# A change to a kernel

A Trainium2 kernel in raw Bass. Each change is traced through the code before it is run; then its result is given, and at the end why.

## The inputs

From the reference program:

~~~python
D_MODEL = 1024
BATCH = 1
SEQ = 512
DEPTH = 1
H_A = 8
DQK_A = D_MODEL // 16
DV_A = D_MODEL // 8
QK_A = H_A * DQK_A
V_A = H_A * DV_A
CHUNK = 64
CONV_K = 4
H_B = 8
HD_B = D_MODEL // 8
W_B = H_B * HD_B
QBLK = 128
D_FF = 4 * D_MODEL
EPS = 1e-6
IN_SIZES = (QK_A, QK_A, V_A, V_A, H_A, H_A, W_B, W_B, W_B, D_MODEL, D_MODEL)
IN_COLS = sum(IN_SIZES)
MLA_HEADS = 8
MLA_Q_RANK = 256
MLA_KV_RANK = 128
MLA_NOPE_DIM = 64
MLA_ROPE_DIM = 32
MLA_QK_DIM = MLA_NOPE_DIM + MLA_ROPE_DIM
MLA_V_DIM = 64
MLA_WIDTH = MLA_HEADS * MLA_V_DIM
DSA_HEADS = 8
DSA_KV_HEADS = 2
DSA_HEAD_DIM = 64
DSA_WIDTH = DSA_HEADS * DSA_HEAD_DIM
DSA_ROT_DIM = DSA_HEAD_DIM // 4
IDX_HEADS = 8
IDX_DIM = 32
IDX_ROT_DIM = IDX_DIM // 4
INDEX_TOPK_MAX = 256
ROPE_THETA = 500000.0
Q_BLOCK = 128
NORM_EPS = 1e-6
D_IN = sum(IN_SPLITS)
_drawn_inputs = setup_inputs
def setup_inputs(seed=0):
    out = dict(first_inputs(seed))
    for name, value in second_inputs(seed + 1).items():
        if name != "x":
            out[name + "_2"] = value
    return out
def setup_inputs(seed=0):
    import zlib
    import numpy as np
    out = dict(_drawn_inputs(seed))
    spreads = {}
    factors = {'b_gate': 8.0,
     'sb_q_norm_g': 3.314,
     'sb_k_norm_g': 3.095,
     'norm_gain_2': 8.0,
     'b_merge_2': 41.744,
     'mla_q_norm_2': 8.0,
     'mla_kv_norm_2': 8.0,
     'mla_q_gain_2': 8.0,
     'mla_k_gain_2': 8.0,
     'dsa_q_gain_2': 8.0,
     'dsa_k_gain_2': 8.0}
    for name, (base, spread) in spreads.items():
        noise = np.random.default_rng([zlib.crc32(name.encode()), seed]).standard_normal(out[name].shape)
        drawn = base * np.exp(spread * noise) if base else spread * noise
        out[name] = __import__('jax').numpy.asarray(drawn.astype(out[name].dtype))
    for name, factor in factors.items():
        out[name] = (out[name] * factor).astype(out[name].dtype)
    return out
~~~

## The kernel

This version passes the check below. Parts that the changes do not touch are left out, as marked.

~~~python
from contextlib import ExitStack
import numpy as np
import concourse.bass as bass
from concourse import mybir
F32 = mybir.dt.float32
F32R = mybir.dt.float32r
ALU = mybir.AluOpType
ACT = mybir.ActivationFunctionType
AX = mybir.AxisListType
P = 128
SEQ = 512
TB = SEQ // P
DM = 1024
KT = DM // P
HEADS = 8
FF = 4096
CHUNKS = FF // DM
EPS = 1e-6
DQK_A = 64
HD_B = 128
NEG = -1.0e30
G_GATES = 0
G_HEADS = 1
G_OUT = G_HEADS + 2 * HEADS
G_MLP = G_OUT + 2
G_END1 = G_MLP + 4 * CHUNKS
T_HEADS = 2
T_OUT = T_HEADS + 8 * HEADS
T_MLP = T_OUT + 8
T_END1 = T_MLP + 16 * CHUNKS
TRI = {0: 0, 1: 512, 3: 896, 2: 1024}
TRI_COLS = 1280
QK_M = 96
NOPE = 64
D_D = 64
KV_D = 2
IDX_D = 32
N_FREQ = 28
TAKEN = -3.0e38
PI = float(np.pi)
TWO_PI_HI = 6.28125
TWO_PI_LO = 2 * PI - TWO_PI_HI
ROUND = 1.5 * 2.0 ** 23
G_C = G_END1
G_K = G_C + 1
G_U = G_K + 1
G_Q = G_U + 1
G_L = G_Q + 1
G_BR = G_L + 8
G_FIN = G_BR + 2
N_GROUPS = G_FIN + 2
T_C = T_END1
T_K = T_C + 4
T_U = T_K + 4
N_U = tuple(T_U + i for i in (0, 4, 9, 14))
N_Q = tuple(T_U + i for i in (8, 13, 18, 19))
T_L = T_U + 20
T_BR = T_L + 24
T_FIN = T_BR + 16
T_END = T_FIN + 8
SIN_MAX = 3.1415925
def program(nc, x_in, wall, gains, head_par, sb_gains, b_if, *rest):
    *block2_in, out = rest
    with ExitStack() as ctx:
        def sb(name, shape, dt=F32):
            return ctx.enter_context(nc.sbuf_tensor(name, shape, dt))
        class Signals(dict):
            def __missing__(self, name):
                self[name] = ctx.enter_context(nc.semaphore(name))
                return self[name]
        S = Signals()
        K = 1024
# ... lines 73 to 99 left out
        def at(name, offset, shape, dt=F32):
            return nc.alloc_sbuf_tensor_at(name, shape, dt, offset=base + int(offset))
# ... lines 102 to 112 left out
        (q_b, k_b, sq_q, sq_k, conv, silu, k_a, v_bT, v_aT, v_b, gate_o, gate_a, gate_b) = [
            at(n, (61 + 2 * i) * K, [P, SEQ]) for i, n in enumerate(names)]
# ... lines 115 to 185 left out
        x2_d = nc.dram_tensor("x2", [SEQ, DM], F32, kind="Internal").ap()
        gates_d = nc.dram_tensor("gates", [3 * KT, P, SEQ], F32, kind="Internal").ap()
        o_d = nc.dram_tensor("heads_out", [KT, P, SEQ], F32, kind="Internal").ap()
        def bcast(ap, shape):
            return ap.broadcast_to(shape)
# ... lines 191 to 193 left out
        def q_pair(j):
            return q_b3[:, :, 2 * j:2 * j + 2]
        LOW = {3: 0, 2: 512, 0: 896, 1: 1024}
        TOPB = {1: 1024, 2: 512, 3: 0}
        proj = ctx.enter_context(nc.psum_tensor("proj", [P, 2, 512], F32))
        pa = ctx.enter_context(nc.psum_tensor("pa", [P, 3 * 512], F32))
        pm = ctx.enter_context(nc.psum_tensor("pm", [P, 3 * 512], F32))
        rows_d = nc.dram_tensor("gate_rows", [HEADS, SEQ], F32, kind="Internal").ap()
        by_tok = pm[:, 0:1024].rearrange("p (b n) -> p b n", b=2)[:, :, 0:2 * (P + 1)].rearrange("p b (q n) -> p b q n", q=2)
        block = ctx.enter_context(nc.Block())
        def tiles_by(g):
            return 2 + 4 * g
        def load_half(g, half, first=False):
            if not first:
                nc.sync.wait_ge(S["w_lo_done"], 2 * g + half - 1)
            nc.sync.dma_start(w_raw[:, half], wall[bass.ds(g, 1), :, 4 * half:4 * half + 4, :]
                              .rearrange("a p k n -> p (a k) n")).then_inc(S[f"w_landed{half}"], 16)
        def split_hi(g, slot, half, first=False, used=None):
            nc.scalar.wait_ge(S[f"w_landed{half}"], 16 * g)
            if not first:
                nc.scalar.wait_ge(S["tile_made"], tiles_by(g - 2) if used is None else used)
            nc.scalar.activation(w_hi[:, slot, 4 * half:4 * half + 4, :], w_raw[:, half], ACT.Copy)\
                .then_inc(S["w_hi_done"], 1)
        def split_lo(g, slot, half):
            nc.vector.wait_ge(S[f"w_landed{half}"], 16 * g)
            nc.vector.wait_ge(S["w_hi_done"], 2 * g + half + 1)
            nc.vector.tensor_tensor(w_lo[:, slot, 4 * half:4 * half + 4, :], w_raw[:, half],
                                    w_hi[:, slot, 4 * half:4 * half + 4, :], ALU.subtract)\
                .then_inc(S["w_lo_done"], 1)
        def project(g, slot, n, bank, j, tokens=False, act=None, kts=KT, k0=0, first=False, ready=None,
                    last=None, cols=512):
            a_hi, a_lo = act or (h_hi, h_lo)
            if not first:
                nc.tensor.wait_ge(S["tile_free"], n - 1)
            c = slice(j * P, (j + 1) * P)
            for k in range(kts):
                if k == 0:
                    nc.tensor.wait_ge(S["w_lo_done"], 2 * g + 1 + k0 // 4)
                elif k + k0 == 4:
                    nc.tensor.wait_ge(S["w_lo_done"], 2 * g + 2)
                if ready:
                    nc.tensor.wait_ge(S[ready[0]], ready[1] + k + 1)
                if last and k == kts - 1:
                    nc.tensor.wait_ge(S[last[0]], last[1])
                for q, (w, a) in enumerate(((w_hi, a_hi), (w_hi, a_lo), (w_lo, a_hi))):
                    if tokens:
                        lhsT, rhs = a[:, k, c], w[:, slot, k0 + k, 0:cols]
                    else:
                        lhsT, rhs = w[:, slot, k0 + k, c], a[:, k, :]
                    mm = nc.tensor.matmul(proj[:, bank, 0:cols if tokens else 512], lhsT, rhs, start=(k == 0 and q == 0),
                                          stop=(k == kts - 1 and q == 2))
            return mm
        def made(mm):
            mm.then_inc(S["tile_made"], 1)
        def norm_bank(k):
            if k < 2:
                return proj[:, k]
            return (pa, pm)[(k - 2) // 3][:, 512 * ((k - 2) % 3):512 * ((k - 2) % 3 + 1)]
        def norm_rstd(r, t):
            nc.scalar.activation(xs[:, t], x_res[:, t], ACT.Square, accum_out=ss[:, r, t:t + 1])\
                .then_inc(S["norm_ss"], 1)
            nc.scalar.wait_ge(S["norm_ss"], TB * r + t + 1)
            nc.scalar.activation(lnv[:, r, t:t + 1], ss[:, r, t:t + 1], ACT.Ln, bias=eps[:, 0:1], scale=1.0 / DM)\
                .then_inc(S["norm_ln"], 1)
            nc.scalar.wait_ge(S["norm_ln"], TB * r + t + 1)
            nc.scalar.activation(rstd[:, r, t:t + 1], lnv[:, r, t:t + 1], ACT.Exp, scale=-0.5).then_inc(S["norm_rstd"], 1)
        def norm_hi(r, k):
            nc.scalar.wait_ge(S["norm_turned"], KT * r + k + 1)
            nc.scalar.activation(h_hi[:, k], norm_bank(k), ACT.Copy, scale=gain[:, KT * r + k:KT * r + k + 1])\
                .then_inc(S["norm_hi"], 1)
        def norm_scale(r, t):
            nc.vector.wait_ge(S["norm_rstd"], TB * r + t + 1)
            nc.vector.tensor_scalar(xs[:, t], x_res[:, t], rstd[:, r, t:t + 1], None, ALU.mult)\
                .then_inc(S["norm_scaled"], 1)
        def norm_lo(r, k):
            nc.vector.wait_ge(S["norm_hi"], KT * r + k + 1)
            nc.vector.scalar_tensor_tensor(h_lo[:, k], norm_bank(k), gain[:, KT * r + k:KT * r + k + 1],
                                           h_hi[:, k], ALU.mult, ALU.subtract).then_inc(S["norm_lo"], 1)
        def norm_pe(r, tiles_before):
            if tiles_before:
                nc.tensor.wait_ge(S["tile_free"], tiles_before)
            for t in range(TB):
                nc.tensor.wait_ge(S["norm_scaled"], TB * r + t + 1)
                for k in range(KT):
                    mm = nc.tensor.transpose(norm_bank(k)[:, t * P:(t + 1) * P], xs[:, t, k * P:(k + 1) * P], ident[:, :])
                    if t == TB - 1:
                        mm.then_inc(S["norm_turned"], 1)
# ... lines 281 to 283 left out
        ANGLES = [
# ... lines 285 to 297 left out
        def _(sp_):
            nc.sync.wait_ge(S["x_first2"], 16)
            for half in (0, 1):
                ks = slice(4 * half, 4 * half + 4)
                nc.sync.dma_start(wg_raw[:, ks], wall[G_GATES, :, ks, 0:P]).then_inc(S["wg_landed"], 16)
            load_half(1, 0, first=True)
            load_half(1, 1, first=True)
            for i, name in enumerate(("o_stored", "gates_stored0", "gates_stored1")):
                nc.sync.dma_start(tick[:, 24 + 3 * i:27 + 3 * i], block2_in[3][:, 0:3]).then_inc(S[name], 16)
# ... lines 307 to 316 left out
        @block.gpsimd
        def _(pool):
            gp = nc.gpsimd
            gp.memset(eps[:, 0:1], EPS).then_inc(S["consts"], 1)
            gp.memset(ident[:, :], 0.0).then_inc(S["c0"], 1)
            gp.memset(ones[:, :], 1.0).then_inc(S["c0"], 1)
            gp.wait_ge(S["c0"], 2)
            gp.affine_select(out=ident[:, :], in_=ident[:, :], compare_op=ALU.not_equal, fill=1.0, base=0,
                             pattern=[[-1, P]], channel_multiplier=1).then_inc(S["consts"], 1)
            for dst, src in ((gain, gains), (bif, b_if), (hp, head_par), (sbg, sb_gains), (c_gain, c_gains),
                             (merge_bias, b_merge)):
                gp.dma_start(dst[:], src).then_inc(S["par_landed"], 16)
            gp.memset(one_row[:, :], 1.0).then_inc(S["consts"], 1)
            gp.memset(eps[:, 1:2], EPS * QK_M).then_inc(S["consts"], 1)
            gp.memset(eps[:, 2:3], EPS * D_D).then_inc(S["consts"], 1)
            gp.memset(v_a[:, :, P:P + 1], 1.0).then_inc(S["consts"], 1)
            gp.tensor_copy(ones_r[:, :], ones[:, :]).then_inc(S["consts"], 1)
            gp.wait_ge(S["rows_ready"], 1)
            gp.dma_start(rows_d, g_out[:, 0, :]).then_inc(S["rows_stored"], 16)
            gp.wait_ge(S["rows_stored"], 16)
            for h in range(HEADS):
                if h:
                    gp.wait_ge(S["head_done"], h + 1)
                gp.dma_start(bc[:, :], rows_d[bass.ds(h, 1)].broadcast_to([P, SEQ])).then_inc(S["bc_landed"], 16)
                gp.wait_ge(S["silu_done"], h + 1)
                gp.dma_start(k_a[0:DQK_A, :], silu[DQK_A:P, :]).then_inc(S["ka_landed"], 16)
                gp.wait_ge(S["z_sb"], 2 * h + 2)
                for buf, fill, name in ((keep, 1.0, "keep_masked"), (beta, 0.0, "beta_masked")):
                    for i in range(TB):
                        d = buf[:, LOW[i] + P * i:LOW[i] + P * (i + 1)]
                        gp.affine_select(out=d, in_=d, compare_op=ALU.is_gt, fill=fill, base=0,
                                         pattern=[[-1, P]], channel_multiplier=1).then_inc(S[name], 1)
                gp.wait_ge(S["p_done"], h + 1)
                for i in range(TB):
                    d = decay[:, TRI[i]:TRI[i] + P]
                    gp.affine_select(out=d, in_=d, compare_op=ALU.is_ge, fill=0.0, base=0,
                                     pattern=[[1, P]], channel_multiplier=-1).then_inc(S["p_masked"], 1)
            x_tiles = x_in.rearrange("(t p) d -> p t d", p=P)
            gp.wait_ge(S["a_done"], HEADS)
            for t in (0, 1):
                gp.dma_start(x_res[:, t], x_tiles[:, t]).then_inc(S[f"x_again{t}"], 16)
            gp.wait_ge(S["pv_b_made"], HEADS)
            for t in (2, 3):
                gp.dma_start(x_res[:, t], x_tiles[:, t]).then_inc(S["x_again2"], 16)
            gp.wait_ge(S["head_done"], HEADS + 1)
            for dst, src in ((pos_i, positions), (freqs, inv_freq.broadcast_to([P, N_FREQ])),
                             (rope_g, wide_gains.broadcast_to([P, 96]))):
                gp.dma_start(dst[:], src).then_inc(S["par_landed"], 16)
            gp.wait_ge(S["tile_free"], T_END1)
            gp.dma_start(x2_d.rearrange("(t p) d -> p t d", p=P), x_res[:, :, :]).then_inc(S["x2_stored"], 16)
# ... lines 367 to 394 left out
        def _(act):
# ... lines 396 to 401 left out
            for t in range(TB):
                if t % 2:
                    a.wait_ge(S["sq_dve"], t // 2 + 1)
                else:
                    a.wait_ge(S[f"x_first{t}"], 16)
                    a.activation(xs[:, t], x_res[:, t], ACT.Square, accum_out=ss[:, 0, t:t + 1])\
                        .then_inc(S["norm_ss"], 1 if t == 0 else TB - 1)
                    a.wait_ge(S["norm_ss"], 1 if t == 0 else TB)
                a.activation(lnv[:, 0, t:t + 1], ss[:, 0, t:t + 1], ACT.Ln, bias=eps[:, 0:1], scale=1.0 / DM)\
                    .then_inc(S["norm_ln"], 1)
# ... lines 412 to 416 left out
            for k in range(KT):
                norm_hi(0, k)
            split_hi(1, 1, 0, first=True)
            split_hi(1, 1, 1, first=True)
            a.wait_ge(S["tile_made"], 2)
            a.activation(g_i[:, :], proj[0:HEADS, 1], ACT.Identity, bias=bif[:, 0:1]).then_inc(S["tile_free"], 1)
# ... lines 423 to 431 left out
            with a.Fori(0, HEADS) as h:
# ... lines 433 to 461 left out
                a.activation(v_aT[:, :], proj[:, 0], ACT.Copy).then_inc(S["tile_free"], 1)
                a.activation(silu[:, :], conv[:, :], ACT.Sigmoid).then_inc(S["silu_sig"], 1)
                a.preload_act_table_set("natural_log_exp_and_others")
                split_hi(ga + 2, 1, 1)
# ... lines 466 to 528 left out
            def evac(n, dst, src=None, wait=None):
                a.wait_ge(S["tile_made"], n + 1)
                a.activation(dst, proj[:, n % 2, 0:512] if src is None else src, ACT.Copy).then_inc(S["tile_free"], 1)
            def split(g):
                for hf in (0, 1):
                    split_hi(g, g % 2, hf)
            def root(n, summed, r, bias):
                a.wait_ge(S["c_summed"], summed)
                a.activation(r, r, ACT.Ln, bias=bias).then_inc(S["c_ln"], 1)
                a.wait_ge(S["c_ln"], n)
                a.activation(r, r, ACT.Exp, scale=-0.5).then_inc(S["c_root"], 1)
            def latent_squares(t):
                a.wait_ge(S["rope"], 4 * (4 + t))
                a.wait_ge(S["tile_free"], N_U[t] + 4)
                a.activation(sq_qa[:, :], q_a2[:, t], ACT.Square).then_inc(S["c_squared"], 1)
                a.activation(sq_ka[:, :].rearrange("p (h d) -> p h d", h=HEADS), k_a3[:, t, :, 0:NOPE], ACT.Square)\
                    .then_inc(S["c_squared"], 1)
            def latent_root(t):
                root(TB + t + 1, 3 * t + 3, qk_ss[:, t], eps[:, 1:2])
            def latent_evac(t):
                n = N_U[t]
                a.wait_ge(S["tile_free"], n)
                for q, dst in enumerate((q_a2[:, t, 0:512], q_a2[:, t, 512:768], k_a3[:, t, :, 0:NOPE], v_a2[:, t])):
                    src = proj[:, (n + q) % 2, 0:256 if q == 1 else 512]
                    if q == 2:
                        src = src.rearrange("p (h d) -> p h d", h=HEADS)
                    a.wait_ge(S["tile_made"], n + q + 1)
                    a.activation(dst, src, ACT.Copy).then_inc(S["tile_free"], 1)
            def evac_k(t):
                n = T_K + t
                a.wait_ge(S["tile_made"], n + 1)
                a.activation(kv_b2[:, :, t], proj[:, n % 2, 0:256].rearrange("p (w d) -> p w d", w=2), ACT.Copy)
                a.activation(t_k[:, t], proj[:, n % 2, 256:512], ACT.Copy).then_inc(S["tile_free"], 1)
            def idx_rel(h):
                a.wait_ge(S["idx_made"], h + 1)
                if h >= 2:
                    a.wait_ge(S["idx_sum"], 4 * (h - 1))
                a.activation(rel[h % 2][:, :], (pm if h % 2 else pa)[:, 0:TRI_COLS], ACT.Relu).then_inc(S["idx_relu"], 1)
            split(G_K)
            for t in range(TB):
# ... lines 569 to 619 left out
            def sparse_square(j, x):
                a.wait_ge(S["tile_free"], T_L)
                a.activation(sq_b[j if j == "k" else min(j, 1)][:, :, :].rearrange("p t (h d) -> p t h d", h=2), x, ACT.Square)\
                    .then_inc(S["c_squared"], 1)
            def sparse_root(j):
                if j == "k":
                    r = kb_ss[:, :, :].rearrange("p t h -> p (t h)")
                    a.wait_ge(S["c_summed"], 14)
                    a.activation(r, r, ACT.Ln, bias=eps[:, 0:1], scale=1.0 / D_D).then_inc(S["c_ln"], 1)
                    a.wait_ge(S["c_ln"], 10)
                    a.activation(r, r, ACT.Exp, scale=-0.5).then_inc(S["c_root"], 1)
                else:
                    root(9 + j + (j > 0), 13 + j + (j > 0), qb_ss[:, j].rearrange("p t h -> p (t h)"), eps[:, 2:3])
            def latent_turns(u, B):
                X = (pa, pm)[u]
                a.wait_ge(S[f"qk_turned{u}"], B + 1)
                a.activation(qT[u][0:QK_M, :], X[0:QK_M, 0:512], ACT.Copy, scale=c_gain[0:QK_M, 3:4]).then_inc(S[f"qk_sb{u}"], 1)
                a.activation(kT[u][0:QK_M, :], X[0:QK_M, 512:1024], ACT.Copy, scale=c_gain[0:QK_M, 4:5])\
                    .then_inc(S[f"qk_sb{u}"], 1)
            def sparse_q(B):
                a.wait_ge(S["qk_turned0"], B + 1)
                a.activation(qT[0][:, :], pm[:, 1024:1536], ACT.Copy, scale=c_gain[:, 5:6]).then_inc(S["qk_sb0"], 1)
            def sparse_k():
                a.wait_ge(S["qk_turned1"], 5)
                for i in range(KV_D):
                    a.activation(kT[i][:, :], pm[:, 512 * i:512 * (i + 1)], ACT.Copy, scale=c_gain[:, 6:7])\
                        .then_inc(S["qk_sb1"], 1)
            def head_exp(u, B):
                a.wait_ge(S[f"nmax{u}"], B + 1)
                for i in range(TB):
                    x = p_sb[u][:, LOW[i]:LOW[i] + P * (i + 1)]
                    a.activation(x, x, ACT.Exp, bias=mx[:, u, i:i + 1], accum_out=row_sum[:, u, i:i + 1])\
                        .then_inc(S[f"p_exp{u}"], 1)
            def head_pT(u, B):
                X = (pa, pm)[u]
                a.wait_ge(S[f"p_turned{u}"], B + 1)
                a.activation(pT[u][:, :], X[:, 0:TRI_COLS], ACT.Copy).then_inc(S[f"pT_sb{u}"], 1)
            def head_out(B, o):
                a.wait_ge(S["pv"], B + 1)
                a.activation(o, pa[:, 0:512], ACT.Copy).then_inc(S["o_sb"], 1)
            def gate_sigmoid(i):
                a.wait_ge(S["o_times_g"], i + 1)
                a.activation(g_all[:, i], g_all[:, i], ACT.Sigmoid).then_inc(S["g_sig"], 1)
            def gated_hi(i):
                a.wait_ge(S["o_gated"], i + 1)
                a.activation(og_hi[:, i], o_all[:, i], ACT.Copy).then_inc(S["oh_hi"], 1)
            def gate(c, s, i):
                n = T_L + 6 * c + 3 * s + i
                q = (s + i) % 2
                a.wait_ge(S["tile_made"], n + 1)
                a.wait_ge(S[f"gates_stored{q}"], 16 * (3 * c + (3 * s + i) // 2) + 16)
                a.activation(gate_st[:, q], proj[:, q], ACT.Copy).then_inc(S["tile_free"], 1)
                a.wait_ge(S["tile_free"], n + 1)
                a.dma_start(gates_d[bass.ds(n - T_L, 1)].rearrange("a p n -> p (a n)"), gate_st[:, q])\
                    .then_inc(S[f"gates_stored{q}"], 16)
# ... lines 675 to 727 left out
            def merge_gates(js):
                for j in js:
                    a.wait_ge(S["m_landed0" if j < 5 else "m_landed1" if j < 10 else "m_landed2"], 16)
                    a.activation(m_all[:, j], m_all[:, j], ACT.Sigmoid, bias=merge_bias[:, j:j + 1]).then_inc(S["m_sig"], 1)
            merge_gates((0, 1))
# ... lines 733 to 749 left out
        def _(dve):
# ... lines 751 to 754 left out
            def square_sum(t):
                v.wait_ge(S[f"x_first{t}"], 16)
                v.tensor_tensor_reduce(xs[:, t], x_res[:, t], x_res[:, t], 1.0, 0.0, ALU.mult, ALU.add, ss[:, 0, t:t + 1])\
                    .then_inc(S["sq_dve"], 1)
# ... lines 759 to 788 left out
            for i, dst in enumerate((a_col, e_col)):
                v.tensor_copy(dst[:, :, :], pm[:, TB * HEADS * i:TB * HEADS * (i + 1)].rearrange("p (t h) -> p t h", h=HEADS))\
                    .then_inc(S["a_col"], 1)
            v.wait_ge(S["a_col"], 2)
            with v.Fori(0, HEADS) as h:
# ... lines 794 to 799 left out
                split_lo(ga + 1, 0, 0)
                for j, sq in enumerate((sq_q, sq_k)):
                    v.wait_ge(S["tile_free"], T_HEADS + 8 * h + j + 1)
                    v.tensor_tensor(sq_lo[:, j], sq[:, :], sq_hi[:, j], ALU.subtract).then_inc(S["sq_lo"], 1)
                split_lo(ga + 1, 0, 1)
                for j, (raw, r) in enumerate(((q_b, sq_q), (k_b, sq_k))):
                    v.wait_ge(S["rms_b"], 2 * h + j + 1)
                    v.scalar_tensor_tensor(raw[:, :], raw[:, :], sbg[:, j:j + 1], r[:, :], ALU.mult, ALU.mult)\
                        .then_inc(S["qk_normed"], 1)
                v.wait_ge(S["par_head"], 3 * h + 3)
                v.wait_ge(S["pad_zero"], h + 2)
                v.wait_ge(S["tile_free"], T_HEADS + 8 * h + 3)
                v.tensor_scalar(conv[:, :], qk_pad[:, 0:SEQ], par[:, 0:1], None, ALU.mult).then_inc(S["conv"], 1)
                for j in range(1, 4):
                    v.wait_ge(S["conv"], 4 * h + j)
                    v.scalar_tensor_tensor(conv[:, :], qk_pad[:, j:j + SEQ], par[:, j:j + 1], conv[:, :],
                                           ALU.mult, ALU.add).then_inc(S["conv"], 1)
                split_lo(ga + 2, 1, 0)
                v.wait_ge(S["bc_landed"], 16 * h + 16)
                for i in range(TB):
                    v.tensor_scalar(decay[:, TRI[i]:TRI[i] + SEQ - P * i], bc[:, P * i:], col[:, i:i + 1], 0.0,
                                    ALU.add, ALU.min).then_inc(S["arg_a"], 1)
                v.wait_ge(S["silu_sig"], h + 1)
                v.tensor_tensor(silu[:, :], silu[:, :], conv[:, :], ALU.mult).then_inc(S["silu_done"], 1)
                v.wait_ge(S["keep_masked"], 4 * h + 4)
                for i in (3, 2, 1, 0):
                    n = P * (i + 1)
                    x, o = keep[:, LOW[i]:LOW[i] + n], kept[:, LOW[i]:LOW[i] + n]
                    v.tensor_tensor_scan(o[:, ::-1], x[:, ::-1], ones[:, 0:1].broadcast_to([P, n]), 1.0, ALU.mult, ALU.mult)\
                        .then_inc(S["kept"], 1)
                v.wait_ge(S["beta_masked"], 4 * h + 4)
                v.wait_ge(S["kept"], 4 * h + 4)
                v.tensor_tensor(beta[:, 0:TRI_COLS - 1], beta[:, 0:TRI_COLS - 1], kept[:, 1:TRI_COLS], ALU.mult)\
                    .then_inc(S["a_done"], 1)
                split_lo(ga + 2, 1, 1)
                v.wait_ge(S["s_made"], h + 1)
                v.wait_ge(S["decay_exp"], h + 1)
                v.scalar_tensor_tensor(decay[:, :], pm[:, 0:TRI_COLS], DQK_A ** -0.5, decay[:, :], ALU.mult, ALU.mult)\
                    .then_inc(S["p_done"], 1)
                v.wait_ge(S["num_sq"], 4 * h + 4)
                for i, (sign, least) in enumerate(((-1.0, floor[:, :]), (1.0, tok[:, 0]))):
                    if i:
                        v.wait_ge(S["den_dve"], 3 * h + 1)
                    v.scalar_tensor_tensor(tok[:, 0].rearrange("p (b q) -> p b q", b=2), by_tok[:, :, :, P], sign,
                                           least.rearrange("p (b q) -> p b q", b=2), ALU.mult, ALU.max)\
                        .then_inc(S["den_dve"], 1)
                v.wait_ge(S["den_dve"], 3 * h + 2)
                v.scalar_tensor_tensor(tok[:, 1], tok[:, 0], EPS * P, tok[:, 0], ALU.mult, ALU.mult).then_inc(S["den_dve"], 1)
                v.wait_ge(S["den_dve"], 3 * h + 3)
# ... lines 849 to 854 left out
                v.wait_ge(S["gate_sig"], 2 * h + 1)
                v.scalar_tensor_tensor(scl[:, :], pm[:, 1024:1536], par[:, 4:5], gate_o[:, :], ALU.mult, ALU.mult)\
                    .then_inc(S["y"], 1)
                v.wait_ge(S["gate_sig"], 2 * h + 2)
# ... lines 859 to 872 left out
            for g in range(G_OUT, G_MLP):
                split_lo(g + 1, (g + 1) % 2, 0)
                for t in range(TB):
                    n = T_OUT + 4 * (g - G_OUT) + t
                    v.wait_ge(S[f"x_again{min(t, 2)}"], 16 if t < 2 else 32)
                    v.wait_ge(S["tile_free"], n)
                    v.wait_ge(S["tile_made"], n + 1)
# ... lines 880 to 935 left out
            def rope(x, T, h, half, tab_c, tab_s, scratch):
                x1, x2 = x[:, :, :, 0:half], x[:, :, :, half:2 * half]
                A_, B_ = [b[:, 0:T * h * 2 * half].rearrange("p (t h d) -> p t h d", t=T, h=h) for b in scratch]
                def tab(b, i0, i1):
                    return b[:, :, None, i0:i1].broadcast_to([P, T, h, i1 - i0])
# ... lines 941 to 950 left out
            def split(g):
                for hf in (0, 1):
                    split_lo(g, g % 2, hf)
            def latent_sums(t):
                v.wait_ge(S["c_squared"], TB + 2 * t + 1)
                v.tensor_reduce(qk_ss[:, t, 0:HEADS], sq_qa[:, :].rearrange("p (h d) -> p h d", d=QK_M), AX.X, ALU.add)\
                    .then_inc(S["c_summed"], 1)
                v.wait_ge(S["c_squared"], TB + 2 * t + 2)
                v.tensor_reduce(qk_ss[:, t, HEADS:], sq_ka[:, :].rearrange("p (h d) -> p h d", d=NOPE), AX.X, ALU.add)\
                    .then_inc(S["c_summed"], 1)
                v.wait_ge(S["c_summed"], 3 * t + 2)
                v.tensor_scalar(qk_ss[:, t, HEADS:], qk_ss[:, t, HEADS:], c_ss[:, t, 2:3], None, ALU.add)\
                    .then_inc(S["c_summed"], 1)
            def latent_rope(t):
                v.wait_ge(S["c_summed"], 3 * t + 3)
                rope(q_a3[:, t:t + 1, :, NOPE:QK_M], 1, HEADS, 16, mq_c[:, t:t + 1], mq_s[:, t:t + 1], scratch)
            def latent_keys(t):
                v.wait_ge(S["c_root"], TB + t + 1)
                r = qk_ss[:, t, HEADS:, None]
                v.tensor_tensor(k_a3[:, t, :, 0:NOPE], k_a3[:, t, :, 0:NOPE], r.broadcast_to([P, HEADS, NOPE]), ALU.mult)\
                    .then_inc(S["ka_done"], 1)
                v.tensor_tensor(k_a3[:, t, :, NOPE:QK_M], t_c[:, t, None, 384:416].broadcast_to([P, HEADS, 32]),
                                r.broadcast_to([P, HEADS, 32]), ALU.mult).then_inc(S["ka_done"], 1)
            def idx_add(h):
                v.wait_ge(S["idx_relu"], h + 1)
                if h:
                    v.wait_ge(S["idx_sum"], 4 * h)
                for i in range(TB):
                    c = slice(LOW[i], LOW[i] + P * (i + 1))
                    v.scalar_tensor_tensor(idx[:, c], rel[h % 2][:, c], w_idx[:, i, h:h + 1],
                                           idx[:, c] if h else causal[:, 384 - P * i:512], ALU.mult, ALU.add)\
                        .then_inc(S["idx_sum"], 1)
            split(G_K)
            for t in range(TB):
                v.wait_ge(S["c_root"], t + 1)
                for m, c in enumerate((slice(0, 256), slice(256, 384))):
                    v.tensor_scalar(t_c[:, t, c], t_c[:, t, c], c_ss[:, t, m:m + 1], None, ALU.mult).then_inc(S["c_scaled"], 1)
            rope(t_c[:, :, 384:416].rearrange("p t (h d) -> p t h d", h=1), TB, 1, 16, mk_c, mk_s, scratch)
# ... lines 989 to 995 left out
            for m in range(3):
                v.wait_ge(S["c_hi"], m + 1)
                dst, hi = (cq_lo[:, m], cq_hi[:, m]) if m < 2 else (ckv_lo[:, 0], ckv_hi[:, 0])
                v.scalar_tensor_tensor(dst, pa[:, 512 * m:512 * (m + 1)], c_gain[:, m:m + 1], hi, ALU.mult, ALU.subtract)\
                    .then_inc(S["c_lo"], 1)
# ... lines 1001 to 1032 left out
            def sparse_sums(n, j, dst):
                v.wait_ge(S["c_squared"], n)
                v.tensor_reduce(dst, sq_b[j][:, :, :].rearrange("p t (h d) -> p t h d", h=2), AX.X, ALU.add)\
                    .then_inc(S["c_summed"], 1)
            def sparse_rope(j):
                v.wait_ge(S["c_summed"], 13 + j + (j > 0))
                rope(q_pair(j)[:, :, :, 0:16], TB, 2, 8, dq_c, dq_s, rope_s[min(j, 1)])
            def sparse_keys():
                v.wait_ge(S["c_root"], 10)
                v.tensor_tensor(k_b3, k_b3, kb_ss[:, :, :, None].broadcast_to([P, TB, KV_D, D_D]), ALU.mult)\
                    .then_inc(S["kb_scaled"], 1)
                v.wait_ge(S["kb_scaled"], 1)
                v.wait_ge(S["c_summed"], 14)
                rope(k_b3[:, :, :, 0:16], TB, KV_D, 8, dk_c, dk_s, rope_s["k"])
            holds = [0]
            def held(value, name):
                v.wait_ge(S[name], value)
                v.memset(tick[:, holds[0]:holds[0] + 1], 0.0)
                holds[0] = (holds[0] + 1) % 24
            def head_max(u, B, mask, scale):
                X = (pa, pm)[u]
                held(B + 1, f"scores{u}")
                for i in range(TB):
                    c = slice(LOW[i], LOW[i] + P * (i + 1))
                    v.tensor_tensor_reduce(p_sb[u][:, c], X[:, c], mask(i), scale(i), -3.0e38, ALU.add, ALU.max,
                                           mx[:, u, i:i + 1]).then_inc(S[f"smax{u}"], 1)
                v.wait_ge(S[f"smax{u}"], 4 * B + 4)
                v.tensor_scalar(mx[:, u, :], mx[:, u, :], -1.0, None, ALU.mult).then_inc(S[f"nmax{u}"], 1)
            def head_norm(u, B):
                v.wait_ge(S[f"p_exp{u}"], 4 * B + 4)
                v.reciprocal(row_sum[:, u, :], row_sum[:, u, :]).then_inc(S[f"rden{u}"], 1)
                v.wait_ge(S[f"rden{u}"], B + 1)
                for i in range(TB):
                    x = p_sb[u][:, LOW[i]:LOW[i] + P * (i + 1)]
                    v.tensor_scalar(x, x, row_sum[:, u, i:i + 1], None, ALU.mult).then_inc(S[f"p_norm{u}"], 1)
            def top(b, r):
                held(12 * b + 3 * r + 1, "top_out")
                for i in range(1, TB):
                    v.max(top8[:, i - 1, :], idx[:, LOW[i]:LOW[i] + P * (i + 1)]).then_inc(S["top_max"], 1)
                held(12 * b + 3 * r + 3, "top_max")
                for i in range(1, TB):
                    x = idx[:, LOW[i]:LOW[i] + P * (i + 1)]
                    v.match_replace(x, top8[:, i - 1, :], x, TAKEN).then_inc(S["top_out"], 1)
# ... lines 1076 to 1097 left out
            def times_g(i):
                v.tensor_tensor(o_all[:, i], o_all[:, i], g_all[:, i], ALU.mult).then_inc(S["o_times_g"], 1)
            def gated(i):
                v.wait_ge(S["g_sig"], i + 1)
                v.tensor_tensor(o_all[:, i], o_all[:, i], g_all[:, i], ALU.mult).then_inc(S["o_gated"], 1)
            def low(i):
                v.wait_ge(S["oh_hi"], i + 1)
                v.tensor_tensor(og_lo[:, i], o_all[:, i], og_hi[:, i], ALU.subtract).then_inc(S["oh_lo"], 1)
# ... lines 1106 to 1129 left out
            def merged_low(i):
                v.wait_ge(S["mg_hi"], i + 1)
                v.tensor_tensor(h_lo[:, i], m_all[:, KT + i], h_hi[:, i], ALU.subtract).then_inc(S["mg_lo"], 1)
# ... lines 1133 to 1163 left out
        def _(pe):
            t_ = nc.tensor
            t_.wait_ge(S["consts"], 2)
            norm_pe(0, 0)
            t_.wait_ge(S["w_lo_done"], 2)
            for k in range(KT):
                t_.wait_ge(S["norm_lo"], max(k, 1) + 1)
                for q, (w, a) in enumerate(((wg_hi, h_hi), (wg_hi, h_lo), (wg_lo, h_hi))):
                    mm = t_.matmul(proj[:, 1], w[:, k, :], a[:, k, :], start=(k == 0 and q == 0),
                                   stop=(k == KT - 1 and q == 2))
            mm.then_inc(S["tile_made"], 2)
            t_.wait_ge(S["consts"], 7)
            def gate_rows():
                t_.wait_ge(S["rows_a"], 1)
                for t in range(TB):
                    t_.transpose(pm[:, HEADS * t:HEADS * (t + 1)], g_a[:, t * P:(t + 1) * P], ident[0:HEADS, 0:HEADS])
                t_.wait_ge(S["rows_act"], 4)
                for t in range(TB):
                    mm = t_.transpose(pm[:, HEADS * (TB + t):HEADS * (TB + t + 1)], g_out[:, 1, t * P:(t + 1) * P],
                                      ident[0:HEADS, 0:HEADS])
                mm.then_inc(S["a_turned"], 1)
            def head(h, first=False):
                n = T_HEADS + 8 * h
                ga = G_HEADS + 2 * h
                def tile(j):
                    made(project(ga + j // 4, (1 + j // 4) % 2, n + j, j % 2, j % 4, first=first and j == 0))
                def triangle(out_, lhsT, rhs, rows=P):
                    for i in range(TB):
                        mm = t_.matmul(out_[:, TRI[i]:TRI[i] + SEQ - P * i], lhsT[0:rows, P * i:P * (i + 1)],
                                       rhs[0:rows, P * i:], start=True, stop=True)
                    return mm
                def weighted(out_, keys, weights):
                    for i in range(TB):
                        mm = t_.matmul(out_[:, P * i:SEQ], keys(i), weights[:, TRI[i]:TRI[i] + SEQ - P * i],
                                       start=(i == 0), stop=(i == TB - 1))
                    return mm
                tile(0)
                tile(1)
                if first:
                    gate_rows()
                tile(2)
                t_.wait_ge(S["head_done"], h + 1)
                for j in range(2):
                    t_.wait_ge(S["sq_lo"], 2 * h + j + 1)
                    t_.matmul(pa[:, 512 * j:512 * (j + 1)], ones_r[:, :], sq_hi[:, j], start=True, stop=False)
                    t_.matmul(pa[:, 512 * j:512 * (j + 1)], ones_r[:, :], sq_lo[:, j], start=False, stop=True)\
                        .then_inc(S["ssq_made"], 1)
                tile(3)
                t_.wait_ge(S["qk_normed"], 2 * h + 2)
                for i in range(TB):
                    mm = t_.matmul(pa[:, LOW[i]:LOW[i] + P * (i + 1)], q_b[:, P * i:P * (i + 1)], k_b[:, 0:P * (i + 1)],
                                   start=True, stop=True)
                mm.then_inc(S["z_made"], 1)
                tile(4)
                tile(5)
                t_.wait_ge(S["tile_free"], n + 5)
                t_.wait_ge(S["z_sb"], 2 * h + 2)
                for m, vT in enumerate((v_bT, v_aT)):
                    for i in range(TB):
                        mm = t_.transpose(pa[:, 512 * m + P * i:512 * m + P * (i + 1)], vT[:, P * i:P * (i + 1)], ident[:, :])
                mm.then_inc(S["v_turned"], 1)
                t_.wait_ge(S["a_col"], 2)
                t_.wait_ge(S["ka_landed"], 16 * h + 16)
                triangle(pm, k_a, silu, DQK_A).then_inc(S["s_made"], 1)
                tile(6)
                t_.wait_ge(S["a_done"], h + 1)
                t_.wait_ge(S["v_sb"], 2 * h + 2)
                for j in range(TB):
                    for i in range(j, TB):
                        o = TRI[j] + P * (i - j)
                        mm = t_.transpose(pa[:, o:o + P], beta[:, LOW[i] + P * j:LOW[i] + P * (j + 1)], ident[:, :])
                mm.then_inc(S["a_turned_b"], 1)
                t_.wait_ge(S["p_masked"], 4 * h + 4)
                for t in range(TB):
                    for i in range(t + 1):
                        o = TRI[i] + P * (t - i)
                        mm = t_.matmul(by_tok[:, t // 2, t % 2, :], decay[:, o:o + P], v_a[:, i, :],
                                       start=(i == 0), stop=(i == t))
                mm.then_inc(S["num_made"], 1)
                tile(7)
                t_.wait_ge(S["y_tok"], h + 1)
                for t in range(TB):
                    mm = t_.transpose(pm[:, 1024 + P * t:1024 + P * (t + 1)], y_tok[:, P * t:P * (t + 1)], ident[:, :])
                mm.then_inc(S["y_turned"], 1)
                t_.wait_ge(S["a_b"], h + 1)
                weighted(pa[:, 0:512], lambda i: v_b[:, P * i:P * (i + 1)], aT).then_inc(S["pv_b_made"], 1)
            head(0, first=True)
            with t_.Fori(1, HEADS) as h:
                head(h)
            t_.wait_ge(S["head_done"], HEADS)
            for g in range(G_OUT, G_MLP):
                for t in range(TB):
                    i = 4 * (g - G_OUT) + t
                    made(project(g, g % 2, T_OUT + i, i % 2, t, tokens=True, act=(y_hi, y_lo),
                                 last=("head_done", HEADS + 1) if i == 0 else None))
            norm_pe(1, T_MLP)
            with t_.Fori(0, CHUNKS) as c:
                g = G_MLP + 4 * c
                n = T_MLP + 16 * c
                for i in range(8):
                    made(project(g + i // 4, (1 + i // 4) % 2, n + i, i % 2, i % 4, ready=("norm_lo", KT) if i == 0 else None))
                for i in range(8, 16):
                    made(project(g + i // 4, (1 + i // 4) % 2, n + i, i % 2, i % 4,
                                 tokens=True, act=(act_hi, act_lo), ready=("a_lo_done", 8 * c) if i == 8 else None))
            norm_pe(2, T_END1)
            def tokens(g, n0, tiles, cols=512):
                for t in tiles:
                    made(project(g, g % 2, n0 + t, (n0 + t) % 2, t, tokens=True, cols=cols,
                                 ready=("norm_lo", 2 * KT) if g == G_C and t == 0 else None))
            def queries(t):
                made(project(G_Q, G_Q % 2, N_Q[t], N_Q[t] % 2, t, tokens=True))
            def latents(t):
                if t == 0:
                    t_.wait_ge(S["c_lo"], 3)
                for q, (act_, kts, k0, cols) in enumerate((((cq_hi, cq_lo), 2, 0, 512), ((cq_hi, cq_lo), 2, 2, 256),
                                                           ((ckv_hi, ckv_lo), 1, 4, 512), ((ckv_hi, ckv_lo), 1, 5, 512))):
                    n = N_U[t] + q
                    made(project(G_U, G_U % 2, n, n % 2, t, tokens=True, act=act_, kts=kts, k0=k0, cols=cols))
            def idx_pair(p):
                if p == 0:
                    t_.wait_ge(S["qi_sb"], 3)
                else:
                    t_.wait_ge(S["idx_relu"], 2 * p)
                g = p // 2
                for i in range(TB):
                    for u, X in enumerate((pa, pm)):
                        rows = slice(IDX_D * ((2 * p + u) % 4), IDX_D * ((2 * p + u) % 4 + 1))
                        mm = t_.matmul(X[:, LOW[i]:LOW[i] + P * (i + 1)], t_c[rows, i, P * g:P * (g + 1)],
                                       t_c[rows, 0:i + 1, 256:384], start=True, stop=True)
                        if i == TB - 1:
                            mm.then_inc(S["idx_made"], 1)
# ... lines 1295 to 1309 left out
            for g in range(2):
                for t in range(TB):
                    mm = t_.transpose(pm[:, 512 * g + P * t:512 * g + P * (t + 1)], t_k[:, t, P * g:P * (g + 1)], ident[:, :])
            mm.then_inc(S["qi_turned"], 1)
            queries(0)
# ... lines 1315 to 1324 left out
            def gate(B, s, i):
                made(project(G_L + B, 1 - s, T_L + 3 * B + i, (s + i) % 2, i))
            def latent_turn(u, B):
                X = (pa, pm)[u]
                if u == 0 and B:
                    t_.wait_ge(S["o_sb"], B)
                h0 = QK_M * (2 * B + u)
                for w, src in enumerate((q_a2, k_a2)):
                    for t in range(TB):
                        mm = t_.transpose(X[0:QK_M, 512 * w + P * t:512 * w + P * (t + 1)], src[:, t, h0:h0 + QK_M], ident[:, :])
                mm.then_inc(S[f"qk_turned{u}"], 1)
            def latent_scores(u, B):
                X = (pa, pm)[u]
                t_.wait_ge(S[f"qk_sb{u}"], 2 * B + 2)
                for i in range(TB):
                    mm = t_.matmul(X[:, LOW[i]:LOW[i] + P * (i + 1)], qT[u][0:QK_M, P * i:P * (i + 1)],
                                   kT[u][0:QK_M, 0:P * (i + 1)], start=True, stop=True)
                mm.then_inc(S[f"scores{u}"], 1)
            def sparse_turn_q(B):
                t_.wait_ge(S["pT_sb1"], B)
                t_.wait_ge(S["rope"], 4 * (9 if B == 4 else 6 + B))
                for t in range(TB):
                    mm = t_.transpose(pm[:, 1024 + P * t:1024 + P * (t + 1)], q_b2[:, t, P * (B - 4):P * (B - 3)], ident[:, :])
                mm.then_inc(S["qk_turned0"], 1)
            def sparse_turn_k():
                t_.wait_ge(S["k_dup"], 2 * KV_D)
                t_.wait_ge(S["pT_sb1"], 4)
                for i in range(KV_D):
                    for t in range(TB):
                        mm = t_.transpose(pm[:, 512 * i + P * t:512 * i + P * (t + 1)], k_dup[i][:, t, :], ident[:, :])
                mm.then_inc(S["qk_turned1"], 1)
            def sparse_scores(B):
# ... lines 1357 to 1359 left out
                for i in (2, 0, 1, 3):
                    if i == 3:
                        t_.wait_ge(S["o_sb"], B)
                    for u, X in enumerate((pa, pm)):
                        r = slice(D_D * u, D_D * (u + 1))
                        mm = t_.matmul(X[:, LOW[i]:LOW[i] + P * (i + 1)], qT[0][r, P * i:P * (i + 1)],
                                       k[r, 0:P * (i + 1)], start=True, stop=True)
                        if i == 3:
                            mm.then_inc(S[f"scores{u}"], 1)
            def head_pT(u, B):
                X = (pa, pm)[u]
                t_.wait_ge(S[f"p_norm{u}"], 4 * B + 4)
                for j in range(TB):
                    for i in range(j, TB):
                        o = TRI[j] + P * (i - j)
                        mm = t_.transpose(X[:, o:o + P], p_sb[u][:, LOW[i] + P * j:LOW[i] + P * (j + 1)], ident[:, :])
                mm.then_inc(S[f"p_turned{u}"], 1)
            def head_pv(B):
                for u in range(2):
                    t_.wait_ge(S[f"pT_sb{u}"], B + 1)
                for i in range(TB):
                    for u in range(2):
                        c = D_D * (2 * B + u) if B < 4 else D_D * ((B - 4) // 2)
                        mm = t_.matmul(pa[D_D * u:D_D * (u + 1), P * i:SEQ], (v_a2 if B < 4 else kv_b2[:, 1])[:, i, c:c + D_D],
                                       pT[u][:, TRI[i]:TRI[i] + SEQ - P * i], start=(i == 0), stop=(i == TB - 1))
                mm.then_inc(S["pv"], 1)
            t_.wait_ge(S["rope"], 4 * 8)
# ... lines 1387 to 1422 left out
def k_tiles(a):
    return a.reshape(-1, P, a.shape[1]).transpose(1, 0, 2)
def lay_out(v):
    v = {name: np.asarray(a) for name, a in v.items()}
    one = {name: a[0] for name, a in v.items()}
    wall = np.zeros((N_GROUPS, P, KT, 512), np.float32)
    sizes = (512, 512, 1024, 1024, HEADS, HEADS, 1024, 1024, 1024, 1024, 1024)
    q_a, k_a, v_a, o_a, i_a, f_a, q_b, k_b, v_b, g_a, g_b = np.split(k_tiles(one["w_in"]), np.cumsum(sizes)[:-1], axis=2)
# ... lines 1431 to 1486 left out
def kernel(**inputs):
# ... lines 1488 to 1491 left out
    for name, a in lay_out(inputs).items():
        a = np.ascontiguousarray(a)
        arrays[f"in_{name}"] = a
        args.append(nc.dram_tensor(f"in_{name}", a.shape, mybir.dt.from_np(a.dtype), kind="ExternalInput").ap())
    args.append(nc.dram_tensor("result", (SEQ, DM), F32, kind="ExternalOutput").ap())
# ... lines 1497 to 1500 left out
~~~

## The check

Each version is built for the chip and then run in the instruction-level simulator with its race detector on. The run must end, and the outputs must be finite and agree with the reference within bounds. A version can fail by a data race, a semaphore race, a deadlock, NaN or inf, wrong values, a read of memory that it has not written, or a refusal by the build. The simulator fills memory that was never written with NaN and refuses most reads of bytes that still belong to an earlier tile.

## Change 1, to the kernel above

~~~diff
--- before.py
+++ after.py
@@ -338,8 +338,6 @@
                 if h:
                     gp.wait_ge(S["head_done"], h + 1)
                 gp.dma_start(bc[:, :], rows_d[bass.ds(h, 1)].broadcast_to([P, SEQ])).then_inc(S["bc_landed"], 16)
-                gp.wait_ge(S["silu_done"], h + 1)
-                gp.dma_start(k_a[0:DQK_A, :], silu[DQK_A:P, :]).then_inc(S["ka_landed"], 16)
                 gp.wait_ge(S["z_sb"], 2 * h + 2)
                 for buf, fill, name in ((keep, 1.0, "keep_masked"), (beta, 0.0, "beta_masked")):
                     for i in range(TB):
@@ -821,6 +819,9 @@
                                     ALU.add, ALU.min).then_inc(S["arg_a"], 1)
                 v.wait_ge(S["silu_sig"], h + 1)
                 v.tensor_tensor(silu[:, :], silu[:, :], conv[:, :], ALU.mult).then_inc(S["silu_done"], 1)
+                v.wait_ge(S["silu_done"], 3 * h + 1)
+                v.tensor_copy(k_a[0:DQK_A, :], silu[DQK_A:P, :]).then_inc(S["silu_done"], 1)
+                v.tensor_copy(k_a[DQK_A:P, :], silu[0:DQK_A, :]).then_inc(S["silu_done"], 1)
                 v.wait_ge(S["keep_masked"], 4 * h + 4)
                 for i in (3, 2, 1, 0):
                     n = P * (i + 1)
@@ -1187,10 +1188,10 @@
                 ga = G_HEADS + 2 * h
                 def tile(j):
                     made(project(ga + j // 4, (1 + j // 4) % 2, n + j, j % 2, j % 4, first=first and j == 0))
-                def triangle(out_, lhsT, rhs, rows=P):
+                def triangle(out_, lhsT, rhs):
                     for i in range(TB):
-                        mm = t_.matmul(out_[:, TRI[i]:TRI[i] + SEQ - P * i], lhsT[0:rows, P * i:P * (i + 1)],
-                                       rhs[0:rows, P * i:], start=True, stop=True)
+                        mm = t_.matmul(out_[:, TRI[i]:TRI[i] + SEQ - P * i], lhsT[:, P * i:P * (i + 1)],
+                                       rhs[:, P * i:], start=True, stop=True)
                     return mm
                 def weighted(out_, keys, weights):
                     for i in range(TB):
@@ -1223,8 +1224,13 @@
                         mm = t_.transpose(pa[:, 512 * m + P * i:512 * m + P * (i + 1)], vT[:, P * i:P * (i + 1)], ident[:, :])
                 mm.then_inc(S["v_turned"], 1)
                 t_.wait_ge(S["a_col"], 2)
-                t_.wait_ge(S["ka_landed"], 16 * h + 16)
-                triangle(pm, k_a, silu, DQK_A).then_inc(S["s_made"], 1)
+                t_.wait_ge(S["silu_done"], 3 * h + 3)
+                for i in (0, 1, 2, 3):
+                    keys, queries_ = (k_a, silu) if i in (0, 3) else (silu, k_a)
+                    r = slice(0, DQK_A) if i in (0, 3) else slice(DQK_A, P)
+                    mm = t_.matmul(pm[:, TRI[i]:TRI[i] + SEQ - P * i], keys[r, P * i:P * (i + 1)], queries_[r, P * i:],
+                                   start=True, stop=True)
+                mm.then_inc(S["s_made"], 1)
                 tile(6)
                 t_.wait_ge(S["a_done"], h + 1)
                 t_.wait_ge(S["v_sb"], 2 * h + 2)
~~~

### Trace

1. The hunks in order.
- GpSimd: drops `gp.wait_ge(S["silu_done"], h + 1)` and the DMA `k_a[0:DQK_A] <- silu[DQK_A:P]` with its `ka_landed` increment.
- VectorE: after the `silu` product, adds a wait `silu_done >= 3h+1` and two copies, `k_a[0:64] <- silu[64:128]` and `k_a[64:128] <- silu[0:64]`. `silu_done` now gains 3 per head.
- TensorE: `triangle` loses `rows`. No printed caller remains.
- TensorE: the `ka_landed` wait becomes `silu_done >= 3h+3`. Four matmuls into `pm` use rows 0:64 for i = 0, 3 and rows 64:128 for i = 1, 2.

2. Counts on `silu_done`. All three increments come from VectorE.
- h=0: the product gives 1 and the wait asks 1. The copies give 2 and 3, and TensorE asks 3.
- h=3: 10, then 12. TensorE asks 12.
- h=7: 22, then 24. TensorE asks 24.
- Can head h+1's product fill head h's count? It follows both copies in VectorE's FIFO queue. It also waits for `silu_sig >= h+2`. The TensorE threshold 3h+3 takes all increments of heads 0..h.
- `ka_landed` has no printed waiter or incrementer left.
- The ScalarE head body is partly left out, so a further `silu_done` waiter cannot be seen.

3. The waits that go with the removed block. GpSimd loses `silu_done >= h+1`.
- Its next instructions are the `affine_select` masks on `keep` and `beta`, held by `gp.wait_ge(S["z_sb"], 2 * h + 2)`. They touch neither `silu` nor `k_a`.
- The `decay` masks wait on `p_done`, which VectorE raises after the copies.
- In the passing code the masks also came after VectorE's `silu_done` of head h, and so after VectorE's earlier reads of `keep` and `beta` in head h-1. Those reads stay ordered through `gp.wait_ge(S["head_done"], h + 1)` at the loop top.
- Nothing printed depends on the dropped wait.

4. The copies.
- Shapes: `k_a` is allocated `[P, SEQ]`, so rows 64:128 exist. Each copy is [64, 512] fp32, SBUF to SBUF, with one input.
- The read of `silu` after the product is a same-engine read-after-write. The Trainium skill, VectorE: DVE Perf Modes, says this needs a semaphore, and `v.wait_ge(S["silu_done"], 3 * h + 1)` supplies it.
- The two copies write disjoint rows and read only `silu`.
- The input and output start 64 partitions apart. The quadrant hang concerns two SBUF inputs, and these copies have one. Whether the builder accepts a 64-partition shift on a copy is not shown in the printed lines.

5. Write-after-read on `k_a`. Can VectorE's copies in head h+1 overtake TensorE's reads in head h?
- VectorE executes `v.wait_ge(S["s_made"], h + 1)` in head h.
- `s_made` hangs on the last of the four matmuls, and matmuls complete in program order.
- Head h+1's copies come later in VectorE's stream, so this closes.
- ScalarE's next write of `silu` follows VectorE's `conv` of head h+1, which is later in VectorE's stream than head h's copies and its `s_made` wait. Its wait line is left out.
- `k_a[64:128]` is newly written under its own name before its first read. Its offset slot is its own within `names`.

6. Values. The passing code has q in `silu[0:64]` and k in `silu[64:128]`, with lhsT = k and rhs = q.
- After the copies, `k_a[0:64]` = k and `k_a[64:128]` = q.
- i = 0, 3: keys `k_a[0:64]` = k, queries `silu[0:64]` = q.
- i = 1, 2: keys `silu[64:128]` = k, queries `k_a[64:128]` = q.
- In each matmul both operands start on the same partition, 0 or 64. The products equal the old ones.

7. PSUM columns and banks of `pm`, at 512 fp32 per bank, with `TRI = {0: 0, 1: 512, 3: 896, 2: 1024}`.
- i=0: columns 0:512, bank 0, rows 0:64.
- i=1: columns 512:896, bank 1, rows 64:128.
- i=2: columns 1024:1280, bank 2, rows 64:128.
- i=3: columns 896:1024, bank 1, rows 0:64.
- Every output is M = 128, so each covers all four quadrants. No output crosses a bank.
- The second `start=True` into bank 1 clears bits, not data. Nothing accumulates here, so the i=1 result keeps its values.

8. Do two row tiles write one bank at once?
- Bank 1 receives i=1 from row tile 64 and i=3 from row tile 0, on the same quadrants. In the passing code both came from rows 0:64.
- The Trainium skill, PSUM — Partial Sum Buffer, states that different row tiles may not access the same bank at the same time and that software must synchronise them. Two such writes of one tiling mode into one bank × quadrant raise the collision error at 4 or more fp32 columns per matmul.
- The Trainium skill, TensorE: Matmul & The Clock Gate, says matmuls of distinct row groups run concurrently, starting a few ns apart and in program order.
- The loop `for i in (0, 1, 2, 3)` holds no wait, and only the last matmul carries an increment. No semaphore orders i=1 before i=3.

9. Does the intervening i=2 close the gap?
- i=2 shares row tile 64 with i=1, so on the chip it streams behind i=1. i=3 starts no earlier than i=2 starts. In timing, then, i=3 begins about when i=1 has streamed its columns.
- That is an order of starts. i=1's results still drain to PSUM while the following matmul fills the array, and nothing waits for i=1's completion.
- Writes in issue order are enough within one row tile. The rule for row tiles asks for synchronisation, and queue position gives none.
- The passing `idx_pair` and `sparse_scores` alternate row tiles too, but they send them to different tensors, `pa` and `pm`.
- Bank 1 of `pm` is shared across row tiles with only program order between the writes. The suspicion stays open as a bank conflict, first in head 0.

10. Neighbours on TensorE.
- Before the four matmuls stand full-array transposes into `pa`, followed by two waits.
- After them comes `tile(6)` into `proj` bank 0.
- Neither shares a bank with `pm`.
- VectorE's read `pm[:, 0:TRI_COLS]` waits on `s_made`, as before.

11. Weighing.
- Counts, values and the `k_a` ordering close.
- The builder's treatment of the partition-shifted copy would come first if it refused, but no printed line or stated rule makes it refuse.
- The fault that remains is the pair i=1 and i=3 in bank 1 of `pm`, written from different row tiles with no semaphore. It is present in every head.
- The one mitigating point is the i=2 matmul between them, which separates them in time without ordering completion. A detector that counts it as order would let the version pass.
- The forecast is a PSUM bank conflict reported as a race in head 0.

Verdict before the run: it fails with a data race (chance of passing: 42 in 100).

### Result

The version failed with a data race.

~~~text
PsumBankConflict: PSUM bank conflict (core 0): PE WRITE(pm) and the earlier PE WRITE(pm) both use PSUM bank 6, partitions 0-31, and nothing orders them: the earlier instruction is PE instruction #226 and engine PE is only synchronized with PE instructions through #192. PSUM collision: two Tensor Engine matmuls from different row tiles (stationary operands at SBUF partitions 64 and 0, tiling mode 64x128) write the same PSUM bank quadrant (partitions 0-127 and 0-127) without ordering. The PE array runs different row tiles of one tiling mode concurrently; on trn2 this is NRT error 1004 (PSUM_COLLISION) at 4 or more fp32 columns per matmul and silently wrong sums at 1-2 columns.
Prior Instruction I-3253 :  PE Matmult out=[dt.float32@pm_set+512:[[1536, 128], [1, 384]]] in=[dt.float32@k_a_65_set+32896:[[512, 64], [1, 384]], dt.float32@silu_64_set+32896:[[512, 64], [1, 128]]] start_tensor_calc=True stop_tensor_calc=True tile_size=(64, 128) tile_position=(64, 0) 
Current Instruction I-3255 :  PE Matmult out=[dt.float32@pm_set+896:[[1536, 128], [1, 128]]] in=[dt.float32@silu_64_set+384:[[512, 64], [1, 128]], dt.float32@k_a_65_set+384:[[512, 64], [1, 128]]] start_tensor_calc=True stop_tensor_calc=True tile_size=(64, 128) tile_position=(0, 0)  update:S[s_made]++1
~~~

## Trying a fix

Steps 8 and 9 found this. Bank 6 is bank 1 of `pm`; #226 is i=1 from partition 64, the current write is i=3 from partition 0. A repair must give both one row tile: pairing (0, 2) and (1, 3) does so without a wait.

~~~diff
--- before.py
+++ after.py
@@ -1227,6 +1227,6 @@
                 t_.wait_ge(S["silu_done"], 3 * h + 3)
                 for i in (0, 1, 2, 3):
-                    keys, queries_ = (k_a, silu) if i in (0, 3) else (silu, k_a)
-                    r = slice(0, DQK_A) if i in (0, 3) else slice(DQK_A, P)
+                    keys, queries_ = (k_a, silu) if i in (0, 2) else (silu, k_a)
+                    r = slice(0, DQK_A) if i in (0, 2) else slice(DQK_A, P)
                     mm = t_.matmul(pm[:, TRI[i]:TRI[i] + SEQ - P * i], keys[r, P * i:P * (i + 1)], queries_[r, P * i:],
                                    start=True, stop=True)
~~~

Banks 0 and 2 of `pm` now receive one matmul each from partition 0, and bank 1 receives i=1 and i=3 both from partition 64, where queue order suffices. Keys and queries stay paired, and no count changes. The last matmul still raises `s_made` for both row tiles, which in-order completion supports. The remaining risk is an unseen ScalarE waiter on `silu_done`, whose count is now 3 per head; a pass is likely. Chance of passing: 85 in 100.

The patched version passed the check.

The pass confirms that giving i=1 and i=3 one row tile removes the conflict in bank 1 of `pm`, and a ScalarE waiter on `silu_done` in the left-out lines, if there is one, brought no fault. One row tile for both is not the only repair, though the fix says it must be so: a semaphore wait between the two writes would also order them. The patch cures the fault with no added wait and keeps both copies and the use of both row tiles. The patched version was not run on a chip.

## Why change 1 failed

The rule that decides the case is in the Trainium skill, PSUM — Partial Sum Buffer, as step 8 cites it: writes to one bank from different row tiles need software to order them. Disjoint columns and an i=2 matmul issued in between give no such order. Before the change, `triangle(pm, k_a, silu, DQK_A)` took all four matmuls from rows 0:64, one row tile. On a chip an overlap of the two writes raises `PSUM_COLLISION` (status 1004); this was not run.

The trace in hindsight. Steps 7 and 8 decided it, and they hold. The doubt of steps 9 and 11 is settled: the i=2 matmul between the two writes does not count as order. The doubt of steps 4 and 11 on the partition-shifted copies is settled for the build and simulator, since the patched version keeps them and passes. Steps 2 and 5 rested on left-out ScalarE lines (a further `silu_done` waiter, the wait before the `silu` write); the patched version showed no fault there.

To carry over. When a change spreads matmuls over row tiles by slicing operands at different start partitions, map each output's columns to its 512-column PSUM bank. Check that writes of one tiling mode to one bank and quadrant come from a single row tile or have a semaphore wait or an explicit drain between them.
